# A change to a kernel

A Trainium2 kernel in Tile for eight cores. Each change is traced through the code before it is run; then its result is given, and at the end why.

## The inputs

From the reference program:

~~~python
D_MODEL = 2048
BATCH = 1
SEQ = 256
DEPTH = 1
D_MIX = D_MODEL
D_RG = D_MIX // 2
D_S5 = D_MIX - D_RG
RG_HEADS = 16
RG_HEAD_DIM = D_RG // RG_HEADS
RG_CONV_W = 4
RG_C = 8.0
S5_GROUP = 16
S5_GROUPS = D_S5 // S5_GROUP
S5_STATE = 64
DT_MIN = 1e-3
DT_MAX = 1e-1
D_FF = 3 * D_MODEL
FFN_CONV_W = 3
EPS = 1e-6
D_IN = 2 * D_RG + D_S5
kernel_name = "hymba_style_rglru_s5_convffn_block"
_first_inputs = setup_float32
_narrow_inputs = setup_float32
~~~

The reference program's inputs, by name, type and shape, before any split over the cores:

~~~text
x: bfloat16 [1, 256, 2048]
norm1_g: bfloat16 [1, 2048]
w_in: bfloat16 [1, 2048, 3072]
rg_conv_w: bfloat16 [1, 4, 1024]
rg_conv_b: bfloat16 [1, 1024]
rg_wa: bfloat16 [1, 16, 64, 64]
rg_ba: bfloat16 [1, 1024]
rg_wi: bfloat16 [1, 16, 64, 64]
rg_bi: bfloat16 [1, 1024]
rg_lambda: bfloat16 [1, 1024]
s5_log_dt: bfloat16 [1, 64]
s5_a_re: bfloat16 [1, 64, 64]
s5_a_im: bfloat16 [1, 64, 64]
s5_b_re: bfloat16 [1, 64, 64, 16]
s5_b_im: bfloat16 [1, 64, 64, 16]
s5_c_re: bfloat16 [1, 64, 16, 64]
s5_c_im: bfloat16 [1, 64, 16, 64]
s5_d: bfloat16 [1, 1024]
s5_w_glu: bfloat16 [1, 1024, 1024]
s5_b_glu: bfloat16 [1, 1024]
out_norm_rg_g: bfloat16 [1, 1024]
out_norm_s5_g: bfloat16 [1, 1024]
w_out: bfloat16 [1, 2048, 2048]
norm2_g: bfloat16 [1, 2048]
ffn_w_up: bfloat16 [1, 2048, 12288]
ffn_conv_w: bfloat16 [1, 3, 12288]
ffn_conv_b: bfloat16 [1, 12288]
ffn_w_down: bfloat16 [1, 6144, 2048]
final_norm_g: bfloat16 [2048]
~~~

## The kernel

This version passes the check below.

~~~python
import math
import concourse.bass as bass
import concourse.tile as tile
from concourse import mybir
ALL = ("core_a", "core_b", "hbm")
F32 = mybir.dt.float32
BF = mybir.dt.bfloat16
I32 = mybir.dt.int32
ACT = mybir.ActivationFunctionType
ALU = mybir.AluOpType
AX = mybir.AxisListType
L = 4
NC_ = 256 // L
T = 256
EPS = 1e-6
GROUPS = [list(range(8))]
def input_shard_spec():
    return {
        "rg_conv_w": (None, None, ALL),
        "rg_conv_b": (None, ALL),
        "rg_wa": (None, ALL, None, None),
        "rg_ba": (None, ALL),
        "rg_wi": (None, ALL, None, None),
        "rg_bi": (None, ALL),
        "rg_lambda": (None, ALL),
        "s5_log_dt": (None, ALL),
        "s5_a_re": (None, ALL, None),
        "s5_a_im": (None, ALL, None),
        "s5_b_re": (None, ALL, None, None),
        "s5_b_im": (None, ALL, None, None),
        "s5_c_re": (None, ALL, None, None),
        "s5_c_im": (None, ALL, None, None),
        "s5_d": (None, ALL),
        "s5_w_glu": (None, None, ALL),
        "s5_b_glu": (None, ALL),
        "w_out": (None, None, ALL),
        "norm2_g": (None, ALL),
        "ffn_w_down": (None, None, ALL),
        "final_norm_g": (ALL,),
    }
def kernel(tc: tile.TileContext, ins: dict, outs: list) -> None:
    nc = tc.nc
    out = outs[0]
    pid = nc.partition_id()
    V, S, G, PE, SP = nc.vector, nc.scalar, nc.gpsimd, nc.tensor, nc.sync
    def tt(eng, o, a, b, op):
        return eng.tensor_tensor(out=o, in0=a, in1=b, op=op)
    def ts(eng, o, a, s1, s2, op0, op1=None):
        if op1 is None:
            return eng.tensor_scalar(out=o, in0=a, scalar1=s1, scalar2=None, op0=op0)
        return eng.tensor_scalar(out=o, in0=a, scalar1=s1, scalar2=s2, op0=op0, op1=op1)
    def stt(o, a, s, b, op0, op1):
        return V.scalar_tensor_tensor(out=o, in0=a, scalar=s, in1=b, op0=op0, op1=op1)
    with (
        tc.sbuf_pool(name="sb", bufs=1) as sb,
        tc.sbuf_pool(name="wk", bufs=2) as wk,
        tc.sbuf_pool(name="tp2", bufs=6) as tp2,
        tc.sbuf_pool(name="tp1", bufs=7) as tp1,
        tc.psum_pool(name="pb", bufs=1) as pb,
        tc.psum_pool(name="ps", bufs=4) as ps,
    ):
        def st(shape, dt, name):
            return sb.tile(shape, dt, name=name)
        def tg_(shape, dt, tag, name):
            return sb.tile(shape, dt, tag=tag, name=name)
        def f2k(shape, name):
            return tp2.tile(shape, F32, tag="f2k", name=name)
        def f1k(name):
            return tp1.tile([128, 256], F32, tag="f1k", name=name)
        def bank():
            return ps.tile([128, 512], F32, tag="s", name="s")
        def big():
            return pb.tile([128, 4, 512], F32, tag="big", name="big")
        x_sb = tg_([128, 2, 2048], BF, "xf", "x_sb")
        x_src = ins["x"][0].rearrange("(h p) d -> p h d", p=128)
        for c in range(4):
            SP.dma_start(out=x_sb[:, :, c * 512:(c + 1) * 512], in_=x_src[:, :, c * 512:(c + 1) * 512])
        prow = st([128, 128], BF, "prow")
        G.memset(prow[:], 0.0)
        R = {}
        row = 0
        def prm(key, src, n):
            nonlocal row
            R[key] = row
            G.dma_start(out=prow[row:row + n, :], in_=src)
            row += n
        one = lambda k: ins[k][0].rearrange("(n c) -> n c", c=128)
        prm("g1", one("norm1_g"), 16)
        prm("are", ins["s5_a_re"][0].rearrange("(i g) p -> i (g p)", g=2), 4)
        prm("aim", ins["s5_a_im"][0].rearrange("(i g) p -> i (g p)", g=2), 4)
        prm("cw", ins["rg_conv_w"][0], 4)
        prm("cb", one("rg_conv_b"), 1)
        prm("ba", one("rg_ba"), 1)
        prm("bi", one("rg_bi"), 1)
        prm("lam", one("rg_lambda"), 1)
        prm("d", one("s5_d"), 1)
        prm("bg", one("s5_b_glu"), 1)
        prm("grg", one("out_norm_rg_g"), 8)
        prm("gs5", one("out_norm_s5_g"), 8)
        prm("g2", one("norm2_g"), 2)
        R["fw"] = row
        for half in range(2):
            for k in range(3):
                src = ins["ffn_conv_w"][0][k, bass.ds(pid * 768 + half * 6144, 768)]
                G.dma_start(out=prow[row:row + 6, :], in_=src.rearrange("(n c) -> n c", c=128))
                row += 6
        R["fb"] = row
        for half in range(2):
            src = ins["ffn_conv_b"][0][bass.ds(pid * 768 + half * 6144, 768)]
            G.dma_start(out=prow[row:row + 6, :], in_=src.rearrange("(n c) -> n c", c=128))
            row += 6
        ldt = st([4, 2], BF, "ldt")
        G.dma_start(out=ldt[:], in_=ins["s5_log_dt"][0].rearrange("(i g) -> i g", g=2))
        b_sb = st([128, 2, 4, 16], BF, "b_sb")
        c_sb = st([128, 2, 64], BF, "c_sb")
        for r, nm in enumerate(("re", "im")):
            G.dma_start(out=b_sb[:, r], in_=ins["s5_b_" + nm][0].rearrange("(i g) p h -> (g p) i h", g=2))
            G.dma_start(out=c_sb[:, r], in_=ins["s5_c_" + nm][0].rearrange("g h p -> (g h) p"))
        gw = st([128, 2, 128], BF, "gw")
        G.memset(gw[:], 0.0)
        for r, nm in enumerate(("rg_wa", "rg_wi")):
            for h in range(2):
                G.dma_start(out=gw[h * 64:(h + 1) * 64, r, h * 64:(h + 1) * 64], in_=ins[nm][0, h])
        fg = st([128, 256], BF, "fg")
        G.dma_start(out=fg[:], in_=ins["final_norm_g"][:].unsqueeze(0).to_broadcast([128, 256]))
        w_in = tg_([128, 16, 3, 128], BF, "wh", "w_in")
        wi_src = ins["w_in"][0].rearrange("(k p) (s c) -> p k s c", p=128, s=3)
        for c in range(4):
            for s_ in range(3):
                SP.dma_start(out=w_in[:, c * 4:(c + 1) * 4, s_, :],
                             in_=wi_src[:, c * 4:(c + 1) * 4, s_, bass.ds(pid * 128, 128)])
        w_glu = st([128, 8, 128], BF, "w_glu")
        SP.dma_start(out=w_glu[:], in_=ins["s5_w_glu"][0].rearrange("(k p) c -> p k c", p=128))
        w_out = st([128, 16, 256], BF, "w_out")
        SP.dma_start(out=w_out[:], in_=ins["w_out"][0].rearrange("(k p) c -> p k c", p=128))
        w_up = st([128, 16, 2, 768], BF, "w_up")
        wu_src = ins["ffn_w_up"][0].rearrange("(k p) (s c) -> p k s c", p=128, s=2)
        for c in range(4):
            for s_ in range(2):
                SP.dma_start(out=w_up[:, c * 4:(c + 1) * 4, s_, :],
                             in_=wu_src[:, c * 4:(c + 1) * 4, s_, bass.ds(pid * 768, 768)])
        w_dn = st([128, 8, 6, 256], BF, "w_dn")
        wd_src = ins["ffn_w_down"][0].rearrange("(r b p) c -> p r b c", p=128, b=6)
        for c in range(4):
            SP.dma_start(out=w_dn[:, 2 * c:2 * c + 2], in_=wd_src[:, 2 * c:2 * c + 2])
        idf = st([128, 128], F32, "idf")
        G.memset(idf[:], 0.0)
        G.affine_select(out=idf[:], in_=idf[:], compare_op=ALU.not_equal, fill=1.0, base=0,
                        pattern=[[-1, 128]], channel_multiplier=1)
        idb = st([128, 128], BF, "idb")
        V.tensor_copy(out=idb[:], in_=idf[:])
        onesf = st([128, 128], F32, "onesf")
        V.memset(onesf[:], 1.0)
        onesb = st([128, 1], BF, "onesb")
        V.memset(onesb[:], 1.0)
        mhalf = st([128, 2], F32, "mhalf")
        V.memset(mhalf[:], -0.5)
        xT = tg_([128, 16, 256], BF, "xo", "xT")
        ssq = st([128, 4], F32, "ssq")
        xt_ps = big()
        xtv = xt_ps[:].rearrange("p b f -> p (b f)").bitcast(BF).rearrange("p (k t) -> p k t", t=256)
        pT = bank()
        PE.transpose(out=pT[:, 0:64].bitcast(BF), in_=prow[:], identity=idb[:])
        P = st([128, 128], F32, "P")
        V.tensor_copy(out=P[:], in_=pT[:, 0:64].bitcast(BF))
        def pc(key, i=0, n=1):
            return P[:, R[key] + i:R[key] + i + n]
        junk = f2k([128, 512], "junk")[:].bitcast(BF)
        for c in range(4):
            for k in range(4 * c, 4 * c + 4):
                for h in range(2):
                    PE.transpose(out=xtv[:, k, h * 128:(h + 1) * 128], in_=x_sb[:, h, k * 128:(k + 1) * 128],
                                 identity=idb[:])
            tt(V, xT[:, 4 * c:4 * c + 4, :], xtv[:, 4 * c:4 * c + 4, :],
               pc("g1", 4 * c, 4).unsqueeze(2).to_broadcast([128, 4, 256]), ALU.mult)
        for h in range(2):
            for q in range(2):
                S.activation(out=junk, in_=x_sb[:, h, q * 1024:(q + 1) * 1024], func=ACT.Square,
                             accum_out=ssq[:, 2 * h + q:2 * h + q + 1])
        def rstd_bcast(sum2, n, name):
            ms = wk.tile([128, 2], F32, name="ms_" + name)
            ts(V, ms[:], sum2, 1.0 / n, EPS, ALU.mult, ALU.add)
            rs = wk.tile([128, 2], F32, name="rs_" + name)
            tt(G, rs[:], ms[:], mhalf[:], ALU.pow)
            dg = wk.tile([128, 2, 128], F32, tag="dg", name="dg_" + name)
            rb_ps = bank()
            for h in range(2):
                ts(V, dg[:, h], idf[:], rs[:, h:h + 1], None, ALU.mult)
                PE.matmul(out=rb_ps[:, h * 128:(h + 1) * 128], lhsT=onesf[:], rhs=dg[:, h], start=True, stop=True)
            rb = st([128, 256], F32, "rb_" + name)
            V.tensor_copy(out=rb[:], in_=rb_ps[:, 0:256])
            return rb, rs
        ss2 = st([128, 2], F32, "ss2")
        V.tensor_reduce(out=ss2[:], in_=ssq[:].rearrange("p (h q) -> p h q", q=2), axis=AX.X, op=ALU.add)
        rb1, _ = rstd_bcast(ss2[:], 2048, "n1")
        ldx = st([4, 2, 64], BF, "ldx")
        V.tensor_copy(out=ldx[:], in_=ldt[:].unsqueeze(2).to_broadcast([4, 2, 64]))
        ldp = bank()
        PE.transpose(out=ldp[:, 0:2].bitcast(BF), in_=ldx[:].rearrange("p a b -> p (a b)"), identity=idb[0:4, 0:4])
        dt = st([128, 4], F32, "dt")
        S.activation(out=dt[:], in_=ldp[:, 0:2].bitcast(BF), func=ACT.Exp)
        al = st([128, 4], F32, "al")
        S.activation(out=al[:, 0:1], in_=pc("lam"), func=ACT.Abs)
        S.activation(out=al[:, 1:2], in_=al[:, 0:1], func=ACT.Exp, scale=-1.0)
        S.activation(out=al[:, 2:3], in_=al[:, 1:2], func=ACT.Ln, bias=1.0)
        spm = st([128, 4], F32, "spm")
        ts(V, spm[:, 2:3], pc("lam"), -1.0, 0.0, ALU.mult, ALU.max)
        tt(V, spm[:, 3:4], spm[:, 2:3], al[:, 2:3], ALU.add)
        ts(V, spm[:, 0:1], spm[:, 3:4], 4.0, None, ALU.mult)
        ts(V, spm[:, 1:2], spm[:, 3:4], -4.0, None, ALU.mult)
        hb = st([128, 4], F32, "hb")
        for i, k in enumerate(("ba", "bi", "bg")):
            ts(V, hb[:, i:i + 1], pc(k), 0.5, None, ALU.mult)
        KN = NC_ + L + 1
        kv = st([128, KN], F32, "kv")
        G.iota(kv[:, 0:NC_], pattern=[[L, NC_]], base=0, channel_multiplier=0, allow_small_or_imprecise_dtypes=True)
        G.iota(kv[:, NC_:KN], pattern=[[1, L + 1]], base=0, channel_multiplier=0, allow_small_or_imprecise_dtypes=True)
        kx = kv[:, NC_:KN]
        ad = st([128, 2, 4], F32, "ad")
        tt(V, ad[:, 0], pc("are", 0, 4), dt[:], ALU.mult)
        tt(V, ad[:, 1], pc("aim", 0, 4), dt[:], ALU.mult)
        magt = st([128, 4, L + 1], F32, "magt")
        tt(V, magt[:], ad[:, 0].unsqueeze(2).to_broadcast([128, 4, L + 1]),
           kx.unsqueeze(1).to_broadcast([128, 4, L + 1]), ALU.mult)
        mag = st([128, 4, L + 1], F32, "mag")
        S.activation(out=mag[:], in_=magt[:], func=ACT.Exp)
        MAGIC = 12582912.0
        fr = st([128, 3, 4], F32, "fr")
        ts(V, fr[:, 0], ad[:, 1], 1.0 / (2 * math.pi), None, ALU.mult)
        ts(V, fr[:, 1], fr[:, 0], MAGIC, -MAGIC, ALU.add, ALU.add)
        tt(V, fr[:, 2], fr[:, 0], fr[:, 1], ALU.subtract)
        ts(V, fr[:, 2], fr[:, 2], -0.5, 0.5, ALU.max, ALU.min)
        ang = f2k([128, 2, 4, KN], "ang")
        rnd = f2k([128, 2, 4, KN], "rnd")
        tt(V, ang[:, 1], fr[:, 2].unsqueeze(2).to_broadcast([128, 4, KN]),
           kv[:].unsqueeze(1).to_broadcast([128, 4, KN]), ALU.mult)
        ts(V, ang[:, 0], ang[:, 1], 0.25, None, ALU.add)
        ts(V, rnd[:], ang[:], MAGIC, -MAGIC, ALU.add, ALU.add)
        tt(V, ang[:], ang[:], rnd[:], ALU.subtract)
        cs = st([128, 2, 4, KN], F32, "cs")
        S.activation(out=cs[:], in_=ang[:], func=ACT.Sin, scale=6.283185)
        cosc, sinc = cs[:, 0, :, 0:NC_], cs[:, 1, :, 0:NC_]
        Ak = st([128, 2, 4, L + 1], F32, "Ak")
        for r in range(2):
            tt(V, Ak[:, r], cs[:, r, :, NC_:KN], mag[:], ALU.mult)
        rho = st([128, 4, 2, NC_], F32, "rho")
        V.memset(rho[:], 0.0)
        for r in range(2):
            V.tensor_copy(out=rho[:, :, r, 1:NC_], in_=mag[:, :, L:L + 1].to_broadcast([128, 4, NC_ - 1]))
        sm = st([128, 8, 4], F32, "sm")
        are, aim = pc("are", 0, 4), pc("aim", 0, 4)
        tt(V, sm[:, 0], are, are, ALU.mult)
        tt(V, sm[:, 1], aim, aim, ALU.mult)
        tt(V, sm[:, 0], sm[:, 0], sm[:, 1], ALU.add)
        V.reciprocal(out=sm[:, 1], in_=sm[:, 0])
        ts(V, sm[:, 2], Ak[:, 0, :, 1], -1.0, None, ALU.add)
        ni = Ak[:, 1, :, 1]
        tt(V, sm[:, 3], sm[:, 2], are, ALU.mult)
        tt(V, sm[:, 4], ni, aim, ALU.mult)
        tt(V, sm[:, 3], sm[:, 3], sm[:, 4], ALU.add)
        tt(V, sm[:, 5], ni, are, ALU.mult)
        tt(V, sm[:, 6], sm[:, 2], aim, ALU.mult)
        tt(V, sm[:, 5], sm[:, 5], sm[:, 6], ALU.subtract)
        tt(V, sm[:, 3], sm[:, 3], sm[:, 1], ALU.mult)
        tt(V, sm[:, 5], sm[:, 5], sm[:, 1], ALU.mult)
        sre = sm[:, 3].unsqueeze(2).to_broadcast([128, 4, L])
        sim = sm[:, 5].unsqueeze(2).to_broadcast([128, 4, L])
        wt = st([128, 4, 4, L], F32, "wt")
        A0, A1 = Ak[:, 0, :, 0:L], Ak[:, 1, :, 0:L]
        wre, wim = st([128, 4, L], F32, "wre"), st([128, 4, L], F32, "wim")
        tt(V, wt[:, 0], A0, sre, ALU.mult)
        tt(V, wt[:, 1], A1, sim, ALU.mult)
        tt(V, wt[:, 2], A0, sim, ALU.mult)
        tt(V, wt[:, 3], A1, sre, ALU.mult)
        tt(V, wre[:], wt[:, 0], wt[:, 1], ALU.subtract)
        tt(V, wim[:], wt[:, 2], wt[:, 3], ALU.add)
        X = st([128, L, 2, 4, 2, 16], BF, "X")
        G.memset(X[:], 0.0)
        cbx = tg_([128, 3072], F32, "ch", "cbx")
        bx = cbx[:, 2048:3072].rearrange("p (a i j c) -> p a i j c", a=4, i=4, j=L)
        cx = cbx[:, 0:2048].rearrange("p (a i j c) -> p a i j c", a=4, i=4, j=L)
        def bc_b(r):
            return b_sb[:, r].unsqueeze(2).to_broadcast([128, 4, L, 16])
        def bc_w(w):
            return w[:].unsqueeze(3).to_broadcast([128, 4, L, 16])
        tt(V, bx[:, 0], bc_b(0), bc_w(wre), ALU.mult)
        tt(V, bx[:, 1], bc_b(1), bc_w(wim), ALU.mult)
        tt(G, bx[:, 2], bc_b(1), bc_w(wre), ALU.mult)
        tt(G, bx[:, 3], bc_b(0), bc_w(wim), ALU.mult)
        for h in range(2):
            pr = slice(64 * h, 64 * h + 64)
            for r, op in enumerate((ALU.subtract, ALU.add)):
                tt(V if r == 0 else G, X[pr, :, r, :, h, :].rearrange("p t i c -> p i t c"),
                   bx[pr, 2 * r], bx[pr, 2 * r + 1], op)
        wtp = bank()
        wtv = wtp[:].bitcast(BF).rearrange("p (n s) -> p n s", s=128)
        for t_ in range(L):
            for r in range(2):
                PE.transpose(out=wtv[:, 2 * t_ + r, :], in_=X[:, t_, r].rearrange("p i g c -> p (i g c)"),
                             identity=idb[:])
        WT = st([128, 2 * L, 128], BF, "WT")
        V.tensor_copy(out=WT[:], in_=wtv)
        pi = st([128, 1], I32, "pi")
        G.iota(pi[:], pattern=[[0, 1]], base=0, channel_multiplier=1)
        pj = st([128, 2], I32, "pj")
        ts(V, pj[:, 0:1], pi[:], 4, 1, ALU.arith_shift_right, ALU.bitwise_and)
        msk = st([128, 2], F32, "msk")
        V.tensor_copy(out=msk[:, 1:2], in_=pj[:, 0:1])
        ts(V, msk[:, 0:1], msk[:, 1:2], -1.0, 1.0, ALU.mult, ALU.add)
        xc = st([128, 2, 2, 64], BF, "xc")
        for h in range(2):
            ts(V, xc[:, :, h, :], c_sb[:], msk[:, h:h + 1], None, ALU.mult)
        ctp = bank()
        ctv = ctp[:, 0:128].bitcast(BF).rearrange("p (r c) -> p r c", r=2)
        for r in range(2):
            PE.transpose(out=ctv[:, r], in_=xc[:, r].rearrange("p h s -> p (h s)"), identity=idb[:])
        CT = st([128, 2, 4, 32], BF, "CT")
        CTn = st([128, 4, 32], BF, "CTn")
        V.tensor_copy(out=CT[:], in_=ctv.rearrange("p r (i c) -> p r i c", i=4))
        ts(V, CTn[:], CT[:, 1], -1.0, None, ALU.mult)
        CP = st([128, 2, 4, L, 32], BF, "CP")
        def bc_c(r):
            return CT[:, r].unsqueeze(2).to_broadcast([128, 4, L, 32])
        def bc_a(r):
            return Ak[:, r, :, 1:L + 1].unsqueeze(3).to_broadcast([128, 4, L, 32])
        tt(G, cx[:, 0], bc_c(0), bc_a(0), ALU.mult)
        tt(G, cx[:, 1], bc_c(1), bc_a(1), ALU.mult)
        tt(V, cx[:, 2], bc_c(0), bc_a(1), ALU.mult)
        tt(V, cx[:, 3], bc_c(1), bc_a(0), ALU.mult)
        tt(G, CP[:, 0], cx[:, 0], cx[:, 1], ALU.subtract)
        stt(CP[:, 1], cx[:, 2], -1.0, cx[:, 3], ALU.mult, ALU.subtract)
        kp = bank()
        kpv = kp[:, 0:L * 32].rearrange("p (t c) -> p t c", t=L)
        for i in range(4):
            for t_ in range(L):
                for r in range(2):
                    PE.matmul(out=kpv[32 * i:32 * i + 32, t_, :], lhsT=X[:, t_, r, i].rearrange("p g c -> p (g c)"),
                              rhs=CT[:, 0, i, :] if r == 0 else CTn[:, i, :], start=(r == 0), stop=(r == 1),
                              skip_group_check=True, tile_position=(0, 32 * i))
        KT = st([128, L, 128], BF, "KT")
        G.memset(KT[:], 0.0)
        for i in range(4):
            V.tensor_copy(out=KT[32 * i:32 * i + 32, :, 32 * i:32 * i + 32], in_=kpv[32 * i:32 * i + 32])
        dgd = st([128, 128], BF, "dgd")
        ts(V, dgd[:], idf[:], pc("d"), None, ALU.mult)
        dgc = st([128, 4, 128], BF, "dgc")
        for k in range(4):
            ts(V, dgc[:, k], idf[:], pc("cw", k), None, ALU.mult)
        for hf, key in enumerate(("grg", "gs5")):
            tt(G, w_out[:, 8 * hf:8 * hf + 8, :], w_out[:, 8 * hf:8 * hf + 8, :],
               pc(key, 0, 8).unsqueeze(2).to_broadcast([128, 8, 256]), ALU.mult)
        pj_ps = [bank() for _ in range(3)]
        for s_ in (2, 0, 1):
            for k in range(16):
                PE.matmul(out=pj_ps[s_][:, 0:256], lhsT=w_in[:, k, s_, :], rhs=xT[:, k, :],
                          start=(k == 0), stop=(k == 15))
        u_s5 = st([128, L, NC_], BF, "u_s5")
        tt(V, u_s5[:].rearrange("p j c -> p c j"), pj_ps[2][:, 0:256].rearrange("p (c j) -> p c j", j=L),
           rb1[:].rearrange("p (c j) -> p c j", j=L), ALU.mult)
        u_rg = st([128, 260], BF, "u_rg")
        V.memset(u_rg[:, 0:4], 0.0)
        tt(V, u_rg[:, 4:260], pj_ps[0][:, 0:256], rb1[:], ALU.mult)
        gate = st([128, 256], F32, "gate")
        tt(V, gate[:], pj_ps[1][:, 0:256], rb1[:], ALU.mult)
        vp = big()
        for i in range(4):
            for r in range(2):
                for j in range(L):
                    PE.matmul(out=vp[:, i, r * NC_:(r + 1) * NC_],
                              lhsT=WT[32 * i:32 * i + 32, 2 * (L - 1 - j) + r, :],
                              rhs=u_s5[32 * i:32 * i + 32, j, :], start=(j == 0), stop=(j == L - 1),
                              tile_position=(32 * i, 0))
        vv = vp[:, :, 0:2 * NC_].rearrange("p i (r c) -> p i r c", r=2)
        def rot(tab, r):
            return tab.unsqueeze(2).to_broadcast([128, 4, 2, NC_])
        pcos, psin = f2k([128, 4, 2, NC_], "pcos"), f2k([128, 4, 2, NC_], "psin")
        tcos = st([128, 4, 2, NC_], F32, "tcos")
        tsin = st([128, 4, 2, NC_], F32, "tsin")
        for r in range(2):
            G.tensor_copy(out=tcos[:, :, r, :], in_=cosc)
            G.tensor_copy(out=tsin[:, :, r, :], in_=sinc)
        tt(V, pcos[:], vv, tcos[:], ALU.mult)
        tt(V, psin[:], vv, tsin[:], ALU.mult)
        vr = f2k([128, 4, 2, NC_], "vr")
        tt(V, vr[:, :, 0], pcos[:, :, 0], psin[:, :, 1], ALU.add)
        tt(V, vr[:, :, 1], pcos[:, :, 1], psin[:, :, 0], ALU.subtract)
        gs = f2k([128, 4, 2, NC_], "gs")
        fl = lambda t_: t_[:].rearrange("p i r c -> p (i r c)")
        V.tensor_tensor_scan(out=fl(gs), data0=fl(rho), data1=fl(vr), initial=0.0, op0=ALU.mult, op1=ALU.add)
        hc, hs = st([128, 4, 2, NC_], BF, "hc"), st([128, 4, 2, NC_], BF, "hs")
        tt(V, hc[:], gs[:], tcos[:], ALU.mult)
        tt(V, hs[:], gs[:], tsin[:], ALU.mult)
        H = st([128, 4, 2, NC_ + 2], BF, "H")
        V.memset(H[:, :, :, 0:2], 0.0)
        tt(V, H[:, :, 0, 2:], hc[:, :, 0], hs[:, :, 1], ALU.subtract)
        tt(V, H[:, :, 1, 2:], hc[:, :, 1], hs[:, :, 0], ALU.add)
        yp = bank()
        yv = yp[:, 0:256].rearrange("p (j c) -> p j c", j=L)
        for t_ in range(L):
            PE.matmul(out=yv[:, t_:L, :], lhsT=KT[:, t_, :], rhs=u_s5[:, 0:L - t_, :],
                      start=(t_ == 0), stop=False, skip_group_check=True)
        PE.matmul(out=yv, lhsT=dgd[:], rhs=u_s5[:], start=False, stop=False, skip_group_check=True)
        for j in range(L):
            for i in range(4):
                for r in range(2):
                    PE.matmul(out=yv[32 * i:32 * i + 32, j, :], lhsT=CP[:, r, i, j, :],
                              rhs=H[:, i, r, 1:NC_ + 1], start=False, stop=(j == L - 1 and r == 1),
                              skip_group_check=True, tile_position=(0, 32 * i))
        z = st([128, 256], BF, "z")
        S.activation(out=z[:].rearrange("p (c j) -> p j c", j=L), in_=yv, func=ACT.Gelu_apprx_tanh)
        zh = st([128, 256], F32, "zh")
        ts(G, zh[:], z[:], 0.5, 0.0, ALU.mult, ALU.add)
        cp = bank()
        for k in range(4):
            PE.matmul(out=cp[:, 0:256], lhsT=dgc[:, k, :], rhs=u_rg[:, 1 + k:257 + k], start=(k == 0), stop=(k == 3))
        uc = st([128, 256], BF, "uc")
        S.activation(out=uc[:], in_=cp[:, 0:256], func=ACT.Identity, bias=pc("cb"))
        gp = bank()
        gp2 = bank()
        PE.matmul(out=gp[:, 0:256], lhsT=gw[:, 0, :], rhs=uc[:], start=True, stop=True)
        PE.matmul(out=gp2[:, 0:256], lhsT=gw[:, 1, :], rhs=uc[:], start=True, stop=True)
        tr, ti = f1k("tr"), f1k("ti")
        S.activation(out=tr[:], in_=gp[:, 0:256], func=ACT.Tanh, scale=0.5, bias=hb[:, 0:1])
        S.activation(out=ti[:], in_=gp2[:, 0:256], func=ACT.Tanh, scale=0.5, bias=hb[:, 1:2])
        a_ = f1k("a_")
        S.activation(out=a_[:], in_=tr[:], func=ACT.Exp, scale=spm[:, 1:2], bias=spm[:, 1:2])
        th = f1k("th")
        S.activation(out=th[:], in_=tr[:], func=ACT.Tanh, scale=spm[:, 0:1], bias=spm[:, 0:1])
        q = f1k("q")
        stt(q[:], a_[:], 0.25, a_[:], ALU.mult, ALU.mult)
        stt(q[:], q[:], 0.25, th[:], ALU.add, ALU.mult)
        halft = st([128, 256], F32, "halft")
        V.memset(halft[:], 0.5)
        mu = f1k("mu")
        tt(G, mu[:], q[:], halft[:], ALU.pow)
        gi = f1k("gi")
        stt(gi[:], ti[:], 1.0, uc[:], ALU.add, ALU.mult)
        bb = f1k("bb")
        tt(V, bb[:], mu[:], gi[:], ALU.mult)
        hh = f1k("hh")
        V.tensor_tensor_scan(out=hh[:], data0=a_[:], data1=bb[:], initial=0.0, op0=ALU.mult, op1=ALU.add)
        gg = f1k("gg")
        S.activation(out=gg[:], in_=gate[:], func=ACT.Gelu_apprx_tanh)
        yrg = st([128, 256], BF, "yrg")
        tt(V, yrg[:], gg[:], hh[:], ALU.mult)
        z_all = st([128, 8, 256], BF, "z_all")
        rg_all = st([128, 8, 256], BF, "rg_all")
        s5_all = st([128, 8, 256], BF, "s5_all")
        x1_all = st([128, 8, 2, 256], BF, "x1_all")
        sq_all = st([128, 8, 2], F32, "sq_all")
        h_lo = tg_([128, 3, 8, 256], BF, "wh", "h_lo")
        h_hi = tg_([128, 3, 8, 256], BF, "ch", "h_hi")
        h_all = [(h_lo if b < 3 else h_hi)[:, b % 3] for b in range(6)]
        o_all = tg_([128, 8, 2, 256], BF, "xo", "o_all")
        oq_all = st([128, 8, 2], F32, "oq_all")
        shared = [z_all, rg_all, s5_all, x1_all, sq_all, h_lo, h_hi, o_all, oq_all]
        with tc.collective(replica_groups=GROUPS, shared_outs=[t_[:] for t_ in shared], sems=13) as cc:
            sems = list(cc.sems)
            def gather(dst, src):
                sem = sems.pop(0)
                if len(src.shape) == 2:
                    pat = "R p f -> S p R f"
                else:
                    pat = "R p a f -> S p R a f"
                inc = cc.remote_dma_broadcast_einops(dst, src[:], remote_sem=sem, repeat=pat)
                cc.wait_inc(sem, inc, acquire=[dst])
            gather(z_all[:], z)
            gather(rg_all[:], yrg)
            gl = bank()
            for k in range(8):
                PE.matmul(out=gl[:, 0:256], lhsT=w_glu[:, k, :], rhs=z_all[:, k, :], start=(k == 0), stop=(k == 7))
            tg = f1k("tg")
            S.activation(out=tg[:], in_=gl[:, 0:256], func=ACT.Tanh, scale=0.5, bias=hb[:, 2:3])
            ys5 = st([128, 256], BF, "ys5")
            stt(ys5[:], tg[:], 1.0, zh[:], ALU.add, ALU.mult)
            gather(s5_all[:], ys5)
            op_ = big()
            rbs = []
            sqb = tg_([128, 2, 8, 256], BF, "xf", "sqb")
            for hf, src in enumerate((rg_all, s5_all)):
                for m in range(2):
                    for k in range(8):
                        PE.matmul(out=op_[:, 2 * hf + m, 0:256], lhsT=w_out[:, 8 * hf + k, m * 128:(m + 1) * 128],
                                  rhs=src[:, k, :], start=(k == 0), stop=(k == 7))
                sq = sqb[:, hf]
                S.activation(out=sq[:, 0:3], in_=src[:, 0:3], func=ACT.Square)
                tt(V, sq[:, 3:8], src[:, 3:8], src[:, 3:8], ALU.mult)
                sp_ = bank()
                for h in range(2):
                    for k in range(8):
                        PE.matmul(out=sp_[:, h:h + 1], lhsT=sq[:, k, h * 128:(h + 1) * 128], rhs=onesb[:],
                                  start=(k == 0), stop=(k == 7))
                rb, _ = rstd_bcast(sp_[:, 0:2], 1024, f"m{hf}")
                rbs.append(rb)
            xr = f2k([128, 2, 256], "xr")
            opv = lambda hf: op_[:, 2 * hf:2 * hf + 2, 0:256]
            rbb = lambda rb: rb[:].unsqueeze(1).to_broadcast([128, 2, 256])
            xrs = st([128, 2, 256], BF, "xrs")
            x_own = f1k("x_own")[:].bitcast(BF).rearrange("p (h c) -> p h c", h=2)
            SP.dma_start(out=x_own, in_=x_src[:, :, bass.ds(pid * 256, 256)])
            xop = bank()
            xov = xop[:, 0:256].bitcast(BF).rearrange("p (m t) -> p m t", m=2)
            for m in range(2):
                for h in range(2):
                    PE.transpose(out=xov[:, m, h * 128:(h + 1) * 128], in_=x_own[:, h, m * 128:(m + 1) * 128],
                                 identity=idb[:])
            V.tensor_copy(out=xrs[:], in_=xov)
            tt(V, xr[:], opv(0), rbb(rbs[0]), ALU.mult)
            tt(G, xr[:], xr[:], xrs[:], ALU.add)
            x1 = f2k([128, 2, 256], "x1")
            tt(V, x1[:], opv(1), rbb(rbs[1]), ALU.mult)
            tt(V, x1[:], x1[:], xr[:], ALU.add)
            x1g = st([128, 2, 256], BF, "x1g")
            for m in range(2):
                ts(V, x1g[:, m], x1[:, m], pc("g2", m), None, ALU.mult)
            gather(x1_all[:], x1g)
            x1b = st([128, 2, 256], BF, "x1b")
            x1q = st([128, 2, 256], BF, "x1q")
            S.activation(out=x1q[:], in_=x1[:], func=ACT.Square)
            V.tensor_copy(out=x1b[:], in_=x1[:])
            sp_ = bank()
            for h in range(2):
                for m in range(2):
                    PE.matmul(out=sp_[:, h:h + 1], lhsT=x1q[:, m, h * 128:(h + 1) * 128], rhs=onesb[:],
                              start=(m == 0), stop=(m == 1))
            sqo = st([128, 2], F32, "sqo")
            V.tensor_copy(out=sqo[:], in_=sp_[:, 0:2])
            gather(sq_all[:], sqo)
            s2 = st([128, 2], F32, "s2")
            V.tensor_reduce(out=s2[:], in_=sq_all[:].rearrange("p r h -> p h r"), axis=AX.X, op=ALU.add)
            rb2, _ = rstd_bcast(s2[:], 2048, "n2")
            for b in range(6):
                up = bank()
                upv = up[:].rearrange("p (s t) -> p s t", s=2)
                for s_ in range(2):
                    for k in range(16):
                        PE.matmul(out=upv[:, s_], lhsT=w_up[:, k, s_, b * 128:(b + 1) * 128],
                                  rhs=x1_all[:, k // 2, k % 2, :], start=(k == 0), stop=(k == 15))
                ub = f2k([128, 2, 258], "ub")
                V.memset(ub[:, :, 0:2], 0.0)
                tt(V, ub[:, :, 2:258], upv, rbb(rb2), ALU.mult)
                cg = f2k([128, 2, 256], "cg")
                for s_ in range(2):
                    wc = lambda k: pc("fw", (s_ * 3 + k) * 6 + b)
                    S.activation(out=cg[:, s_], in_=ub[:, s_, 2:258], func=ACT.Identity, scale=wc(2),
                                 bias=pc("fb", s_ * 6 + b))
                    stt(cg[:, s_], ub[:, s_, 1:257], wc(1), cg[:, s_], ALU.mult, ALU.add)
                    stt(cg[:, s_], ub[:, s_, 0:256], wc(0), cg[:, s_], ALU.mult, ALU.add)
                ge = f1k("ge")
                S.activation(out=ge[:], in_=cg[:, 0], func=ACT.Gelu_apprx_tanh)
                hb_ = wk.tile([128, 256], BF, tag="hb_", name="hb_")
                tt(V, hb_[:], ge[:], cg[:, 1], ALU.mult)
                gather(h_all[b], hb_)
            dn = big()
            for h in range(2):
                for m in range(2):
                    PE.matmul(out=dn[:, h, m * 128:(m + 1) * 128], lhsT=x1b[:, m, h * 128:(h + 1) * 128], rhs=idb[:],
                              start=(m == 0), stop=False, skip_group_check=True)
            for b in range(6):
                for r in range(8):
                    for h in range(2):
                        PE.matmul(out=dn[:, h, 0:256], lhsT=h_all[b][:, r, h * 128:(h + 1) * 128], rhs=w_dn[:, r, b, :],
                                  start=False, stop=(b == 5 and r == 7), skip_group_check=True)
            og = st([128, 2, 256], BF, "og")
            oq = st([128, 2], F32, "oq")
            for h in range(2):
                S.activation(out=f1k("ju")[:], in_=dn[:, h, 0:256], func=ACT.Square, accum_out=oq[:, h:h + 1])
            tt(V, og[:], dn[:, 0:2, 0:256], fg[:].unsqueeze(1).to_broadcast([128, 2, 256]), ALU.mult)
            gather(o_all[:], og)
            gather(oq_all[:], oq)
        o2 = st([128, 2], F32, "o2")
        V.tensor_reduce(out=o2[:], in_=oq_all[:].rearrange("p r h -> p h r"), axis=AX.X, op=ALU.add)
        ms = st([128, 2], F32, "ms")
        ts(V, ms[:], o2[:], 1.0 / 2048, EPS, ALU.mult, ALU.add)
        rs = st([128, 2], F32, "rs")
        tt(G, rs[:], ms[:], mhalf[:], ALU.pow)
        fin = tg_([128, 2, 8, 256], BF, "xf", "fin")
        for h in range(2):
            ts(V, fin[:, h], o_all[:, :, h, :], rs[:, h:h + 1], None, ALU.mult)
            SP.dma_start(out=out[0, h * 128:(h + 1) * 128, :], in_=fin[:, h].rearrange("p r c -> p (r c)"))
~~~

## The check

Each version is built for the chip and then run in the instruction-level simulator with its race detector on. The run must end, and the outputs must be finite and agree with the reference within bounds. A version can fail by a data race, a semaphore race, a deadlock, NaN or inf, wrong values, a read of memory that it has not written, or a refusal by the build. The simulator fills memory that was never written with NaN and refuses most reads of bytes that still belong to an earlier tile. Tile gives a tile its slot at its first write; tiles of one tag take their slots in the order in which the code first writes them, while other ready work may be reordered; a deadlock over slots is found when the kernel is built. The race detector takes semaphore waits and drains, with what follows from them, as order. Queue order serves between TensorE's matmuls and transposes, except in the row-tile case below; on another engine it does not order a compute instruction's write after an earlier compute instruction's read, whatever the distance. It also counts as data races, when nothing orders them, two engines on one PSUM bank and 32-partition quadrant, reads included; two matmuls from different row tiles of one tiling mode into one bank and quadrant; and two Pool instructions in which different Q7 cores both read or both write the same 16 partitions, the cores being counted from each operand's start partition. A wait on an engine's compute instruction covers its earlier compute instructions. Most reads of SBUF or PSUM bytes last written under another tensor's name are refused, padding included.

## Change 1, to the kernel above

~~~diff
--- before.py
+++ after.py
@@ -71,78 +71,6 @@
             return ps.tile([128, 512], F32, tag="s", name="s")
         def big():
             return pb.tile([128, 4, 512], F32, tag="big", name="big")
-        x_sb = tg_([128, 2, 2048], BF, "xf", "x_sb")
-        x_src = ins["x"][0].rearrange("(h p) d -> p h d", p=128)
-        for c in range(4):
-            SP.dma_start(out=x_sb[:, :, c * 512:(c + 1) * 512], in_=x_src[:, :, c * 512:(c + 1) * 512])
-        prow = st([128, 128], BF, "prow")
-        G.memset(prow[:], 0.0)
-        R = {}
-        row = 0
-        def prm(key, src, n):
-            nonlocal row
-            R[key] = row
-            G.dma_start(out=prow[row:row + n, :], in_=src)
-            row += n
-        one = lambda k: ins[k][0].rearrange("(n c) -> n c", c=128)
-        prm("g1", one("norm1_g"), 16)
-        prm("are", ins["s5_a_re"][0].rearrange("(i g) p -> i (g p)", g=2), 4)
-        prm("aim", ins["s5_a_im"][0].rearrange("(i g) p -> i (g p)", g=2), 4)
-        prm("cw", ins["rg_conv_w"][0], 4)
-        prm("cb", one("rg_conv_b"), 1)
-        prm("ba", one("rg_ba"), 1)
-        prm("bi", one("rg_bi"), 1)
-        prm("lam", one("rg_lambda"), 1)
-        prm("d", one("s5_d"), 1)
-        prm("bg", one("s5_b_glu"), 1)
-        prm("grg", one("out_norm_rg_g"), 8)
-        prm("gs5", one("out_norm_s5_g"), 8)
-        prm("g2", one("norm2_g"), 2)
-        R["fw"] = row
-        for half in range(2):
-            for k in range(3):
-                src = ins["ffn_conv_w"][0][k, bass.ds(pid * 768 + half * 6144, 768)]
-                G.dma_start(out=prow[row:row + 6, :], in_=src.rearrange("(n c) -> n c", c=128))
-                row += 6
-        R["fb"] = row
-        for half in range(2):
-            src = ins["ffn_conv_b"][0][bass.ds(pid * 768 + half * 6144, 768)]
-            G.dma_start(out=prow[row:row + 6, :], in_=src.rearrange("(n c) -> n c", c=128))
-            row += 6
-        ldt = st([4, 2], BF, "ldt")
-        G.dma_start(out=ldt[:], in_=ins["s5_log_dt"][0].rearrange("(i g) -> i g", g=2))
-        b_sb = st([128, 2, 4, 16], BF, "b_sb")
-        c_sb = st([128, 2, 64], BF, "c_sb")
-        for r, nm in enumerate(("re", "im")):
-            G.dma_start(out=b_sb[:, r], in_=ins["s5_b_" + nm][0].rearrange("(i g) p h -> (g p) i h", g=2))
-            G.dma_start(out=c_sb[:, r], in_=ins["s5_c_" + nm][0].rearrange("g h p -> (g h) p"))
-        gw = st([128, 2, 128], BF, "gw")
-        G.memset(gw[:], 0.0)
-        for r, nm in enumerate(("rg_wa", "rg_wi")):
-            for h in range(2):
-                G.dma_start(out=gw[h * 64:(h + 1) * 64, r, h * 64:(h + 1) * 64], in_=ins[nm][0, h])
-        fg = st([128, 256], BF, "fg")
-        G.dma_start(out=fg[:], in_=ins["final_norm_g"][:].unsqueeze(0).to_broadcast([128, 256]))
-        w_in = tg_([128, 16, 3, 128], BF, "wh", "w_in")
-        wi_src = ins["w_in"][0].rearrange("(k p) (s c) -> p k s c", p=128, s=3)
-        for c in range(4):
-            for s_ in range(3):
-                SP.dma_start(out=w_in[:, c * 4:(c + 1) * 4, s_, :],
-                             in_=wi_src[:, c * 4:(c + 1) * 4, s_, bass.ds(pid * 128, 128)])
-        w_glu = st([128, 8, 128], BF, "w_glu")
-        SP.dma_start(out=w_glu[:], in_=ins["s5_w_glu"][0].rearrange("(k p) c -> p k c", p=128))
-        w_out = st([128, 16, 256], BF, "w_out")
-        SP.dma_start(out=w_out[:], in_=ins["w_out"][0].rearrange("(k p) c -> p k c", p=128))
-        w_up = st([128, 16, 2, 768], BF, "w_up")
-        wu_src = ins["ffn_w_up"][0].rearrange("(k p) (s c) -> p k s c", p=128, s=2)
-        for c in range(4):
-            for s_ in range(2):
-                SP.dma_start(out=w_up[:, c * 4:(c + 1) * 4, s_, :],
-                             in_=wu_src[:, c * 4:(c + 1) * 4, s_, bass.ds(pid * 768, 768)])
-        w_dn = st([128, 8, 6, 256], BF, "w_dn")
-        wd_src = ins["ffn_w_down"][0].rearrange("(r b p) c -> p r b c", p=128, b=6)
-        for c in range(4):
-            SP.dma_start(out=w_dn[:, 2 * c:2 * c + 2], in_=wd_src[:, 2 * c:2 * c + 2])
         idf = st([128, 128], F32, "idf")
         G.memset(idf[:], 0.0)
         G.affine_select(out=idf[:], in_=idf[:], compare_op=ALU.not_equal, fill=1.0, base=0,
@@ -155,16 +83,87 @@
         V.memset(onesb[:], 1.0)
         mhalf = st([128, 2], F32, "mhalf")
         V.memset(mhalf[:], -0.5)
+        x_sb = tg_([128, 2, 2048], BF, "xf", "x_sb")
+        x_src = ins["x"][0].rearrange("(h p) d -> p h d", p=128)
+        for c in range(4):
+            SP.dma_start(out=x_sb[:, :, c * 512:(c + 1) * 512], in_=x_src[:, :, c * 512:(c + 1) * 512])
+        R = {}
+        prows, pcols, ncols = [], [], []
+        def group(eng, entries):
+            t_ = st([128, 128], BF, f"prow{len(prows)}")
+            row = 0
+            for key, src, n in entries:
+                R[key] = (len(prows), row)
+                eng.dma_start(out=t_[row:row + n, :], in_=src)
+                row += n
+            prows.append(t_)
+            ncols.append(row)
+        def spread(g):
+            n = ncols[g]
+            pT = bank()
+            v = pT[:, 0:n // 2 + n % 2].bitcast(BF)[:, 0:n]
+            PE.transpose(out=v, in_=prows[g][0:n, :], identity=idb[0:n, 0:n])
+            t_ = st([128, n], F32, f"P{g}")
+            V.tensor_copy(out=t_[:], in_=v)
+            pcols.append(t_)
+        def pc(key, i=0, n=1):
+            g, row = R[key]
+            return pcols[g][:, row + i:row + i + n]
+        one = lambda k: ins[k][0].rearrange("(n c) -> n c", c=128)
+        ldt = st([4, 2], BF, "ldt")
+        S.dma_start(out=ldt[:], in_=ins["s5_log_dt"][0].rearrange("(i g) -> i g", g=2))
+        group(S, [
+            ("are", ins["s5_a_re"][0].rearrange("(i g) p -> i (g p)", g=2), 4),
+            ("aim", ins["s5_a_im"][0].rearrange("(i g) p -> i (g p)", g=2), 4),
+            ("g1", one("norm1_g"), 16),
+        ])
+        b_sb = st([128, 2, 4, 16], BF, "b_sb")
+        c_sb = st([128, 2, 64], BF, "c_sb")
+        for r, nm in enumerate(("re", "im")):
+            G.dma_start(out=b_sb[:, r], in_=ins["s5_b_" + nm][0].rearrange("(i g) p h -> (g p) i h", g=2))
+            G.dma_start(out=c_sb[:, r], in_=ins["s5_c_" + nm][0].rearrange("g h p -> (g h) p"))
+        group(G, [
+            ("cw", ins["rg_conv_w"][0], 4),
+            ("cb", one("rg_conv_b"), 1),
+            ("ba", one("rg_ba"), 1),
+            ("bi", one("rg_bi"), 1),
+            ("lam", one("rg_lambda"), 1),
+            ("d", one("s5_d"), 1),
+            ("bg", one("s5_b_glu"), 1),
+        ])
+        gw = st([128, 2, 128], BF, "gw")
+        V.memset(gw[:], 0.0)
+        for r, nm in enumerate(("rg_wa", "rg_wi")):
+            for h in range(2):
+                G.dma_start(out=gw[h * 64:(h + 1) * 64, r, h * 64:(h + 1) * 64], in_=ins[nm][0, h])
+        w_in = tg_([128, 16, 3, 128], BF, "wh", "w_in")
+        wi_src = ins["w_in"][0].rearrange("(k p) (s c) -> p k s c", p=128, s=3)
+        for s_ in (2, 0, 1):
+            for c in range(2):
+                SP.dma_start(out=w_in[:, c * 8:(c + 1) * 8, s_, :],
+                             in_=wi_src[:, c * 8:(c + 1) * 8, s_, bass.ds(pid * 128, 128)])
+        w_glu = st([128, 8, 128], BF, "w_glu")
+        SP.dma_start(out=w_glu[:], in_=ins["s5_w_glu"][0].rearrange("(k p) c -> p k c", p=128))
+        w_out = st([128, 16, 256], BF, "w_out")
+        wo_src = ins["w_out"][0].rearrange("(k p) c -> p k c", p=128)
+        for c in range(2):
+            SP.dma_start(out=w_out[:, 8 * c:8 * c + 8], in_=wo_src[:, 8 * c:8 * c + 8])
+        w_up = st([128, 16, 2, 768], BF, "w_up")
+        wu_src = ins["ffn_w_up"][0].rearrange("(k p) (s c) -> p k s c", p=128, s=2)
+        for hf in range(2):
+            for c in range(4):
+                for s_ in range(2):
+                    SP.dma_start(out=w_up[:, c * 4:(c + 1) * 4, s_, hf * 384:hf * 384 + 384],
+                                 in_=wu_src[:, c * 4:(c + 1) * 4, s_, bass.ds(pid * 768 + hf * 384, 384)])
+        w_dn = st([128, 8, 6, 256], BF, "w_dn")
+        wd_src = ins["ffn_w_down"][0].rearrange("(r b p) c -> p r b c", p=128, b=6)
+        for c in range(8):
+            SP.dma_start(out=w_dn[:, c], in_=wd_src[:, c])
         xT = tg_([128, 16, 256], BF, "xo", "xT")
         ssq = st([128, 4], F32, "ssq")
         xt_ps = big()
         xtv = xt_ps[:].rearrange("p b f -> p (b f)").bitcast(BF).rearrange("p (k t) -> p k t", t=256)
-        pT = bank()
-        PE.transpose(out=pT[:, 0:64].bitcast(BF), in_=prow[:], identity=idb[:])
-        P = st([128, 128], F32, "P")
-        V.tensor_copy(out=P[:], in_=pT[:, 0:64].bitcast(BF))
-        def pc(key, i=0, n=1):
-            return P[:, R[key] + i:R[key] + i + n]
+        spread(0)
         junk = f2k([128, 512], "junk")[:].bitcast(BF)
         for c in range(4):
             for k in range(4 * c, 4 * c + 4):
@@ -199,13 +198,9 @@
         PE.transpose(out=ldp[:, 0:2].bitcast(BF), in_=ldx[:].rearrange("p a b -> p (a b)"), identity=idb[0:4, 0:4])
         dt = st([128, 4], F32, "dt")
         S.activation(out=dt[:], in_=ldp[:, 0:2].bitcast(BF), func=ACT.Exp)
-        al = st([128, 4], F32, "al")
-        S.activation(out=al[:, 0:1], in_=pc("lam"), func=ACT.Abs)
-        S.activation(out=al[:, 1:2], in_=al[:, 0:1], func=ACT.Exp, scale=-1.0)
-        S.activation(out=al[:, 2:3], in_=al[:, 1:2], func=ACT.Ln, bias=1.0)
+        spread(1)
         spm = st([128, 4], F32, "spm")
-        ts(V, spm[:, 2:3], pc("lam"), -1.0, 0.0, ALU.mult, ALU.max)
-        tt(V, spm[:, 3:4], spm[:, 2:3], al[:, 2:3], ALU.add)
+        S.activation(out=spm[:, 3:4], in_=pc("lam"), func=ACT.Softplus, scale=-1.0)
         ts(V, spm[:, 0:1], spm[:, 3:4], 4.0, None, ALU.mult)
         ts(V, spm[:, 1:2], spm[:, 3:4], -4.0, None, ALU.mult)
         hb = st([128, 4], F32, "hb")
@@ -346,6 +341,22 @@
         dgc = st([128, 4, 128], BF, "dgc")
         for k in range(4):
             ts(V, dgc[:, k], idf[:], pc("cw", k), None, ALU.mult)
+        group(G, [
+            ("grg", one("out_norm_rg_g"), 8),
+            ("gs5", one("out_norm_s5_g"), 8),
+            ("g2", one("norm2_g"), 2),
+            ("fw00", ins["ffn_conv_w"][0][0, bass.ds(pid * 768, 768)].rearrange("(n c) -> n c", c=128), 6),
+            ("fw01", ins["ffn_conv_w"][0][1, bass.ds(pid * 768, 768)].rearrange("(n c) -> n c", c=128), 6),
+            ("fw02", ins["ffn_conv_w"][0][2, bass.ds(pid * 768, 768)].rearrange("(n c) -> n c", c=128), 6),
+            ("fw10", ins["ffn_conv_w"][0][0, bass.ds(pid * 768 + 6144, 768)].rearrange("(n c) -> n c", c=128), 6),
+            ("fw11", ins["ffn_conv_w"][0][1, bass.ds(pid * 768 + 6144, 768)].rearrange("(n c) -> n c", c=128), 6),
+            ("fw12", ins["ffn_conv_w"][0][2, bass.ds(pid * 768 + 6144, 768)].rearrange("(n c) -> n c", c=128), 6),
+            ("fb0", ins["ffn_conv_b"][0][bass.ds(pid * 768, 768)].rearrange("(n c) -> n c", c=128), 6),
+            ("fb1", ins["ffn_conv_b"][0][bass.ds(pid * 768 + 6144, 768)].rearrange("(n c) -> n c", c=128), 6),
+        ])
+        fg = st([128, 256], BF, "fg")
+        G.dma_start(out=fg[:], in_=ins["final_norm_g"][:].unsqueeze(0).to_broadcast([128, 256]))
+        spread(2)
         for hf, key in enumerate(("grg", "gs5")):
             tt(G, w_out[:, 8 * hf:8 * hf + 8, :], w_out[:, 8 * hf:8 * hf + 8, :],
                pc(key, 0, 8).unsqueeze(2).to_broadcast([128, 8, 256]), ALU.mult)
@@ -429,10 +440,8 @@
         q = f1k("q")
         stt(q[:], a_[:], 0.25, a_[:], ALU.mult, ALU.mult)
         stt(q[:], q[:], 0.25, th[:], ALU.add, ALU.mult)
-        halft = st([128, 256], F32, "halft")
-        V.memset(halft[:], 0.5)
         mu = f1k("mu")
-        tt(G, mu[:], q[:], halft[:], ALU.pow)
+        S.activation(out=mu[:], in_=q[:], func=ACT.Sqrt)
         gi = f1k("gi")
         stt(gi[:], ti[:], 1.0, uc[:], ALU.add, ALU.mult)
         bb = f1k("bb")
@@ -451,10 +460,10 @@
         h_lo = tg_([128, 3, 8, 256], BF, "wh", "h_lo")
         h_hi = tg_([128, 3, 8, 256], BF, "ch", "h_hi")
         h_all = [(h_lo if b < 3 else h_hi)[:, b % 3] for b in range(6)]
-        o_all = tg_([128, 8, 2, 256], BF, "xo", "o_all")
-        oq_all = st([128, 8, 2], F32, "oq_all")
+        o_all = tg_([128, 2, 8, 256], BF, "xo", "o_all")
+        oq_all = st([128, 2, 8, 1], F32, "oq_all")
         shared = [z_all, rg_all, s5_all, x1_all, sq_all, h_lo, h_hi, o_all, oq_all]
-        with tc.collective(replica_groups=GROUPS, shared_outs=[t_[:] for t_ in shared], sems=13) as cc:
+        with tc.collective(replica_groups=GROUPS, shared_outs=[t_[:] for t_ in shared], sems=15) as cc:
             sems = list(cc.sems)
             def gather(dst, src):
                 sem = sems.pop(0)
@@ -541,9 +550,9 @@
                 tt(V, ub[:, :, 2:258], upv, rbb(rb2), ALU.mult)
                 cg = f2k([128, 2, 256], "cg")
                 for s_ in range(2):
-                    wc = lambda k: pc("fw", (s_ * 3 + k) * 6 + b)
+                    wc = lambda k: pc(f"fw{s_}{k}", b)
                     S.activation(out=cg[:, s_], in_=ub[:, s_, 2:258], func=ACT.Identity, scale=wc(2),
-                                 bias=pc("fb", s_ * 6 + b))
+                                 bias=pc(f"fb{s_}", b))
                     stt(cg[:, s_], ub[:, s_, 1:257], wc(1), cg[:, s_], ALU.mult, ALU.add)
                     stt(cg[:, s_], ub[:, s_, 0:256], wc(0), cg[:, s_], ALU.mult, ALU.add)
                 ge = f1k("ge")
@@ -556,25 +565,26 @@
                 for m in range(2):
                     PE.matmul(out=dn[:, h, m * 128:(m + 1) * 128], lhsT=x1b[:, m, h * 128:(h + 1) * 128], rhs=idb[:],
                               start=(m == 0), stop=False, skip_group_check=True)
-            for b in range(6):
-                for r in range(8):
-                    for h in range(2):
+            for h in range(2):
+                for b in range(6):
+                    for r in range(8):
                         PE.matmul(out=dn[:, h, 0:256], lhsT=h_all[b][:, r, h * 128:(h + 1) * 128], rhs=w_dn[:, r, b, :],
                                   start=False, stop=(b == 5 and r == 7), skip_group_check=True)
-            og = st([128, 2, 256], BF, "og")
-            oq = st([128, 2], F32, "oq")
+            oqs = []
             for h in range(2):
-                S.activation(out=f1k("ju")[:], in_=dn[:, h, 0:256], func=ACT.Square, accum_out=oq[:, h:h + 1])
-            tt(V, og[:], dn[:, 0:2, 0:256], fg[:].unsqueeze(1).to_broadcast([128, 2, 256]), ALU.mult)
-            gather(o_all[:], og)
-            gather(oq_all[:], oq)
-        o2 = st([128, 2], F32, "o2")
-        V.tensor_reduce(out=o2[:], in_=oq_all[:].rearrange("p r h -> p h r"), axis=AX.X, op=ALU.add)
-        ms = st([128, 2], F32, "ms")
-        ts(V, ms[:], o2[:], 1.0 / 2048, EPS, ALU.mult, ALU.add)
-        rs = st([128, 2], F32, "rs")
-        tt(G, rs[:], ms[:], mhalf[:], ALU.pow)
-        fin = tg_([128, 2, 8, 256], BF, "xf", "fin")
+                oq = st([128, 1], F32, f"oq{h}")
+                og = st([128, 256], BF, f"og{h}")
+                S.activation(out=f1k("ju")[:], in_=dn[:, h, 0:256], func=ACT.Square, accum_out=oq[:])
+                tt(V, og[:], dn[:, h, 0:256], fg[:], ALU.mult)
+                gather(o_all[:, h], og)
+                gather(oq_all[:, h], oq)
         for h in range(2):
-            ts(V, fin[:, h], o_all[:, :, h, :], rs[:, h:h + 1], None, ALU.mult)
-            SP.dma_start(out=out[0, h * 128:(h + 1) * 128, :], in_=fin[:, h].rearrange("p r c -> p (r c)"))
+            o2 = st([128, 1], F32, f"o2{h}")
+            V.tensor_reduce(out=o2[:], in_=oq_all[:, h].rearrange("p r o -> p (r o)"), axis=AX.X, op=ALU.add)
+            ms = st([128, 1], F32, f"ms{h}")
+            ts(V, ms[:], o2[:], 1.0 / 2048, EPS, ALU.mult, ALU.add)
+            rs = st([128, 1], F32, f"rs{h}")
+            tt(G, rs[:], ms[:], mhalf[:, 0:1], ALU.pow)
+            fin = (z_all if h == 0 else rg_all)
+            ts(V, fin[:], o_all[:, h], rs[:], None, ALU.mult)
+            SP.dma_start(out=out[0, h * 128:(h + 1) * 128, :], in_=fin[:].rearrange("p r c -> p (r c)"))
~~~

### Trace

1. The diff, in its order.
 - The load block moves below the `idf`/`idb` constants. `prow` (128 rows, zeroed) becomes three tiles `prow0..2`, read through `spread` into `P0..2`.
 - The `gw` memset moves from Pool to Vector. The `w_in`, `w_out`, `w_up` and `w_dn` loads are cut differently.
 - Abs, Exp, Ln, max and add become one `ACT.Softplus`.
 - Group 2, `fg` and `spread(2)` move below `dgc`.
 - `pow` with `halft` becomes `ACT.Sqrt`.
 - `o_all` becomes [128, 2, 8, 256] and `oq_all` [128, 2, 8, 1]; `sems` goes from 13 to 15.
 - `fw`/`fb` get new keys.
 - The down-projection runs `h` outermost, with `og`/`oq` and their gathers per half.
 - The final scale writes `z_all` and `rg_all` in place of `fin`.

2. Group sizes. Group 0 has 4+4+16 = 24 rows, group 1 has 4+1+1+1+1+1+1 = 10, and group 2 has 8+8+2+36+12 = 66. Does `spread` read unwritten rows, now that the memset is gone? It reads `prows[g][0:n, :]`, exactly the DMA'd rows. `idb[0:n, 0:n]` is written by Vector from `idf` earlier in the code.

3. The PSUM side of `spread`. `v = pT[:, 0:n // 2 + n % 2].bitcast(BF)[:, 0:n]` covers 12, 5 and 33 words, holding 24, 10 and 66 bf16. The Trainium skill's PSUM page says that 2-byte transposes write in pairs, a last slot without a partner being paired with zero. All three counts are even and the run is unit-step from a word boundary, so every element lands in place. The output keeps the input's bf16. Each bank holds one transpose, and the Vector copy reads only those n columns.

4. Use before definition? `pc("g1")` comes after `spread(0)`, as do `are` and `aim`. `lam`, `ba`, `bi` and `bg` follow `spread(1)`, which stands just before `spm`. `d`, `cw` and `cb` follow it too. `grg` and `gs5` follow `spread(2)` directly, and `g2`, `fw*` and `fb*` come later. For b = 5, `pc("fw12", 5)` takes the last of six columns. The old index was `(s_ * 3 + k) * 6 + b`, with half outer and k inner; `fw{s_}{k}` has the same sources: offset 0 for half 0, 6144 for half 1. No column moves.

5. Slots of tag `s` (four). `spread(1)` takes a bank after `ldp`, which the `dt` Exp reads. `spread(2)` takes one after `kp`, whose readers are the `KT` copies. The next three go to `pj_ps`. No tile needs a bank held by something that waits on it, so no slot cycle forms.

6. Weight loads. `w_in`: for s_ in 2, 0, 1 and c = 0, 1, k-blocks 0:8 and 8:16, all 48 blocks. `w_out`: 0:8 and 8:16. `w_up`: columns 0:384 and 384:768, four k-quarters, two halves; block b = 2 ends at 384 and b = 3 starts there, so each matmul operand is fully loaded. `w_dn`: c = 0..7, one r each. All are complete. The `gw` memset on Vector precedes Pool DMAs into its diagonal blocks, which Tile orders as a tracked write-after-write on one tile.

7. Softplus. `spm[:, 3]` was max(-lam, 0) + ln(1 + exp(-|lam|)), which is softplus(-lam); the new line computes softplus of `scale=-1.0` times lam, the same quantity. Columns 0 and 1 are derived from it and column 2 is no longer read. Is the function available? The ScalarE page's list ends in an ellipsis and does not name Softplus, so the Trainium skill does not say whether a shipped set holds it. That stays an open risk, with no printed line against it.

8. Sqrt. `q` is (0.25·a² + 0.25)·th, with th = tanh(s·tr + s). Here s is positive and tr is at least -1, so the fused argument is at least 0 and q is non-negative. Sqrt gives no NaN, and its measured error is far below bf16 rounding. Scalar writes `mu`, which Vector then reads. The f1k allocation order is unchanged up to there.

9. Semaphores. Gathers: z, rg, s5, x1 and sq make 5, the h blocks 6, and two halves times (o, oq) 4. The total is 15, equal to `sems=15`, and each pop gives a fresh semaphore. The sources `og` [128, 256] and `oq` [128, 1] are two-dimensional, so the pattern is "R p f -> S p R f". Destinations `o_all[:, h]` [128, 8, 256] and `oq_all[:, h]` [128, 8, 1] match p, R, f.

10. Down-projection. For h = 0, the `x1b` matmul m = 0 has start and clears bank 0's bits; m = 1 overwrites columns 128:256, and 48 matmuls then add with stop at b = 5, r = 7. Bank 1 holds h = 1. Could Scalar's Square of bank 0 collide with the PE's h = 1 run? Those matmuls write bank 1, since `big` gives each index one 2 KiB bank. Square and the `og` multiply both read bank h, and Tile serializes two engines on one bank within a tensor.

11. Output. `fin` is `z_all` for h = 0 and `rg_all` for h = 1, both [128, 8, 256] bf16 like `o_all[:, h]`. Could a peer still be writing `z_all`? Each destination's full increment was waited for with `acquire=[dst]`, and every remote write into it is counted in that wait. Local readers (`w_glu` matmuls for `z_all`; `w_out` matmuls, Square and multiply for `rg_all`) are tracked accesses that the Vector write must follow. The store then reads bytes last written under the same name. Row order (r c) gives column r·256 + c as before.

12. Small operands. `mhalf[:, 0:1]` matches `rs` [128, 1], and `rs[:]` is an fp32 pointer scalar. `oq_all[:, h]` flattens to eight values and reduces to one. Space: `halft`, `al` and the `P` width go while two 256-byte rows come, a net decrease.

13. Weighing. Nothing traced ends in a race, hang or unwritten read. The riskiest new access is the write into the shared `z_all`/`rg_all`, closed by `cc.wait_inc(sem, inc, acquire=[dst])` with the tracked local reads. What remains is whether the build takes Softplus; a refusal there would come first, but no line shows one. The forecast is a pass.

Verdict before the run: it passes the check (chance of passing: 70 in 100).

### Result

The version passed the check.

## Why change 1 passed

A near version read memory that it had not written, or went out of bounds:

~~~text
concourse.bass_interp.WorkerFailure: Worker process crashed during simulation: 1 (exit code 1), 2 (exit code 1), 3 (exit code 1), 4 (exit code 1), 5 (exit code 1), 6 (exit code 1), 7 (exit code 1), 8 (exit code 1)
Worker 1 raised ValueError: prow2_426: access pattern [[768, 3], [1, 768]] at element offset 2304, with 2-byte elements, spans bytes [0, 1536) of each partition, counted from the tensor's first byte there, but the tensor's bytes there are [0, 256). On trn2 a run past the end does not wrap into the next partition: it lands on whatever is allocated after the tensor in the same one. Keep the access inside the tensor, or allocate one tensor that covers the whole range
[cut]
~~~

From that version to this one:

~~~diff
--- before.py
+++ after.py
@@ -95,8 +95,5 @@
             for key, src, n in entries:
                 R[key] = (len(prows), row)
-                dst = t_[row:row + n, :]
-                if len(src.shape) == 3:
-                    dst = dst.rearrange("(a n) c -> a n c", a=src.shape[0])
-                eng.dma_start(out=dst, in_=src)
+                eng.dma_start(out=t_[row:row + n, :], in_=src)
                 row += n
             prows.append(t_)
@@ -349,6 +346,10 @@
             ("gs5", one("out_norm_s5_g"), 8),
             ("g2", one("norm2_g"), 2),
-            ("fw0", ins["ffn_conv_w"][0][:, bass.ds(pid * 768, 768)].rearrange("k (n c) -> k n c", c=128), 18),
-            ("fw1", ins["ffn_conv_w"][0][:, bass.ds(pid * 768 + 6144, 768)].rearrange("k (n c) -> k n c", c=128), 18),
+            ("fw00", ins["ffn_conv_w"][0][0, bass.ds(pid * 768, 768)].rearrange("(n c) -> n c", c=128), 6),
+            ("fw01", ins["ffn_conv_w"][0][1, bass.ds(pid * 768, 768)].rearrange("(n c) -> n c", c=128), 6),
+            ("fw02", ins["ffn_conv_w"][0][2, bass.ds(pid * 768, 768)].rearrange("(n c) -> n c", c=128), 6),
+            ("fw10", ins["ffn_conv_w"][0][0, bass.ds(pid * 768 + 6144, 768)].rearrange("(n c) -> n c", c=128), 6),
+            ("fw11", ins["ffn_conv_w"][0][1, bass.ds(pid * 768 + 6144, 768)].rearrange("(n c) -> n c", c=128), 6),
+            ("fw12", ins["ffn_conv_w"][0][2, bass.ds(pid * 768 + 6144, 768)].rearrange("(n c) -> n c", c=128), 6),
             ("fb0", ins["ffn_conv_b"][0][bass.ds(pid * 768, 768)].rearrange("(n c) -> n c", c=128), 6),
             ("fb1", ins["ffn_conv_b"][0][bass.ds(pid * 768 + 6144, 768)].rearrange("(n c) -> n c", c=128), 6),
@@ -550,5 +551,5 @@
                 cg = f2k([128, 2, 256], "cg")
                 for s_ in range(2):
-                    wc = lambda k: pc(f"fw{s_}", k * 6 + b)
+                    wc = lambda k: pc(f"fw{s_}{k}", b)
                     S.activation(out=cg[:, s_], in_=ub[:, s_, 2:258], func=ACT.Identity, scale=wc(2),
                                  bias=pc(f"fb{s_}", b))
~~~

The place most easily broken is the loading of the FFN taps into group 2's parameter tile. In `group`, each entry now lands by `eng.dma_start(out=t_[row:row + n, :], in_=src)`, and the six keys `fw00` to `fw12` each carry a two-dimensional source of 6 rows by 128. Dim 0 of the destination is therefore the partition, stepping one row, and the rows run 18 to 54 inside the 66 that `spread(2)` reads.

The near version loaded three taps in one DMA through `dst.rearrange("(a n) c -> a n c", a=src.shape[0])`. That makes dim 0 step six rows and puts the row step in a later dim. The message shows it: `[[768, 3], [1, 768]]` at offset 2304, which is row 18 of 128 elements, the row of `fw0`. Each of three partitions is asked for 768 elements, 1536 bytes, where the tile has 256.

The deciding rule, in the SBUF and DMA pages, is that partitions come from dim 0 alone and later steps run on along the same partition. The message states the second half: a run past the end does not wrap into the next partition.

The reading side agrees: `pc(f"fw{s_}{k}", b)` picks the column that `k * 6 + b` picked. The reused output tiles are covered by `cc.wait_inc(sem, inc, acquire=[dst])`: it stops no engine, but this core's later reads and writes of `z_all` and `rg_all` wait for the count.

The trace in hindsight. The forecast was right. Steps 2 and 4 decided it: the rows loaded equal the rows transposed (24, 10, 66), and each `fw` key has its old source. Neither step tested the destination pattern of the DMA, the point where the near version failed.

Step 12 is incomplete, not false, in "two 256-byte rows come, a net decrease". `prow1` and `prow2` add 512 bytes, but `P0` to `P2` take 96, 40 and 264 bytes where `P` took 512. `halft` alone frees 1024, and `fin` shared the `xf` slot, so the decrease stands while the list omits the `P` tiles' sizes.

The result settles the doubt in step 7: the build and simulator take `ACT.Softplus`. Its behaviour on a chip was not tested.

To carry over. When a parameter load that fills several row blocks is merged or split, check that the SBUF side of each DMA steps partitions in dim 0 only, and that its rows and keys match what the transpose and the column lookups read.
